# A change to a kernel

A Trainium2 kernel in Tile. Each change is traced through the code before it is run; then its result is given, and at the end why.

## The inputs

From the reference program:

~~~python
D_MODEL = 1024
BATCH = 1
SEQ = 1024
DEPTH = 1
N_MEM = 256
MIX_WIDTH = D_MODEL
ML_HEADS = 4
ML_WIDTH = MIX_WIDTH // 2
ML_HEAD_DIM = ML_WIDTH // ML_HEADS
ML_CHUNK = 64
ML_CONV = 4
SWA_HEAD_DIM = 64
SWA_WIDTH = MIX_WIDTH - ML_WIDTH
SWA_HEADS = SWA_WIDTH // SWA_HEAD_DIM
SWA_KV_HEADS = SWA_HEADS // 4
SWA_GROUP = SWA_HEADS // SWA_KV_HEADS
SWA_KV_WIDTH = SWA_KV_HEADS * SWA_HEAD_DIM
WINDOW = 128
BLOCK = 128
REL_BUCKETS = 32
REL_MAX_DIST = 128
XA_HEADS = 4
XA_HEAD_DIM = D_MODEL // XA_HEADS
D_FF = 256 * ((8 * D_MODEL // 3 + 255) // 256)
FFN_CONV = 3
ALPHA = (2.0 * DEPTH) ** 0.25
BETA = (8.0 * DEPTH) ** -0.25
EPS = 1e-5
IN_SPLITS = (2 * ML_WIDTH, 3 * ML_WIDTH, 4 * ML_WIDTH, 4 * ML_WIDTH + ML_HEADS, 4 * ML_WIDTH + 2 * ML_HEADS, 4 * ML_WIDTH + 2 * ML_HEADS + SWA_WIDTH, 4 * ML_WIDTH + 2 * ML_HEADS + SWA_WIDTH + SWA_KV_WIDTH)
N_IN = IN_SPLITS[-1] + SWA_KV_WIDTH
kernel_name = "hybrid_mlstm_swa_deepnorm_block"
f32 = jnp.float32
def setup_inputs(seed: int = 0) -> dict:
    key = jax.random.key(seed)
    ks = jax.random.split(key, 24)
    nrm = lambda k, shape, s: jax.random.normal(k, shape, f32) * s
    L = DEPTH
    return {
        'x': nrm(ks[0], (BATCH, SEQ, D_MODEL), 1.0),
        'mem': nrm(ks[1], (BATCH, N_MEM, D_MODEL), 1.0),
        'rel_bias': nrm(ks[2], (REL_BUCKETS, SWA_HEADS), 0.5),
        'w_in': nrm(ks[3], (L, D_MODEL, N_IN), D_MODEL ** -0.5),
        'ml_conv_w': nrm(ks[4], (L, ML_CONV, 2 * ML_WIDTH), ML_CONV ** -0.5),
        'ml_conv_b': nrm(ks[5], (L, 2 * ML_WIDTH), 0.02),
        'ml_i_bias': nrm(ks[6], (L, ML_HEADS), 0.1),
        'ml_f_bias': jnp.linspace(3.0, 6.0, ML_HEADS, dtype=f32)[None, :] + nrm(ks[7], (L, ML_HEADS), 0.1),
        'ml_norm_g': 1.0 + nrm(ks[8], (L, ML_WIDTH), 0.05),
        'swa_sinks': nrm(ks[9], (L, SWA_HEADS), 0.5),
        'w_out': nrm(ks[10], (L, MIX_WIDTH, D_MODEL), BETA * MIX_WIDTH ** -0.5),
        'ln1_g': 1.0 + nrm(ks[11], (L, D_MODEL), 0.05),
        'ln1_b': nrm(ks[12], (L, D_MODEL), 0.02),
        'xa_wq': nrm(ks[13], (L, D_MODEL, D_MODEL), D_MODEL ** -0.5),
        'xa_wkv': nrm(ks[14], (L, D_MODEL, 2 * D_MODEL), D_MODEL ** -0.5),
        'xa_wo': nrm(ks[15], (L, D_MODEL, D_MODEL), BETA * D_MODEL ** -0.5),
        'ln2_g': 1.0 + nrm(ks[16], (L, D_MODEL), 0.05),
        'ln2_b': nrm(ks[17], (L, D_MODEL), 0.02),
        'ffn_w_up': nrm(ks[18], (L, D_MODEL, 2 * D_FF), D_MODEL ** -0.5),
        'ffn_conv_w': nrm(ks[19], (L, FFN_CONV, 2 * D_FF), FFN_CONV ** -0.5),
        'ffn_conv_b': nrm(ks[20], (L, 2 * D_FF), 0.02),
        'ffn_w_down': nrm(ks[21], (L, D_FF, D_MODEL), BETA * D_FF ** -0.5),
        'ln3_g': 1.0 + nrm(ks[22], (L, D_MODEL), 0.05),
        'ln3_b': nrm(ks[23], (L, D_MODEL), 0.02),
    }
def setup_inputs(seed=0):
    import zlib
    import numpy as np
    out = dict(_drawn_inputs(seed))
    spreads = {}
    factors = {'ml_conv_b': 8.0,
     'ml_i_bias': 64.0,
     'ml_norm_g': 6.074,
     'swa_sinks': 23.755,
     'ln1_b': 2.748,
     'ln2_b': 2.716,
     'ffn_conv_b': 6.418,
     'ln3_b': 2.912,
     'rel_bias': 3.546}
    for name, (base, spread) in spreads.items():
        noise = np.random.default_rng([zlib.crc32(name.encode()), seed]).standard_normal(out[name].shape)
        drawn = base * np.exp(spread * noise) if base else spread * noise
        out[name] = __import__('jax').numpy.asarray(drawn.astype(out[name].dtype))
    for name, factor in factors.items():
        out[name] = (out[name] * factor).astype(out[name].dtype)
    return out
~~~

## The kernel

This version passes the check below. Parts that the changes do not touch are left out, as marked.

~~~python
from contextlib import ExitStack
import concourse.bass as bass
import concourse.tile as tile
from concourse import mybir
from concourse.masks import make_identity
from concourse._compat import with_exitstack
F32 = mybir.dt.float32
F32R = mybir.dt.float32r
BF16 = mybir.dt.bfloat16
AF = mybir.ActivationFunctionType
ALU = mybir.AluOpType
AX = mybir.AxisListType.X
PSUM = bass.MemoryType.PSUM
P = 128
S = 1024
D = 1024
KT = 8
NM = 256
DFF = 2816
NFT = DFF // P
ALPHA = 2.0 ** 0.25
EPS = 1e-5
NEG = -1.0e30
@with_exitstack
def decoder_layer_kernel(ctx, tc, t, out):
    nc = tc.nc
    MUL, ADD, SUB, MAX, MIN = ALU.mult, ALU.add, ALU.subtract, ALU.max, ALU.min
    const = ctx.enter_context(tc.tile_pool(name="const", bufs=1))
    order = ExitStack()
    if {mybir.EngineType.PE, mybir.EngineType.Activation, mybir.EngineType.DVE, mybir.EngineType.Pool, mybir.EngineType.SP} is None or {mybir.EngineType.PE, mybir.EngineType.Activation, mybir.EngineType.DVE, mybir.EngineType.Pool, mybir.EngineType.SP}:
        order.enter_context(tc.manual_schedule(engines={mybir.EngineType.PE, mybir.EngineType.Activation, mybir.EngineType.DVE, mybir.EngineType.Pool, mybir.EngineType.SP}))
    wp = ctx.enter_context(tc.tile_pool(name="wp", bufs=3))
    act = ctx.enter_context(tc.tile_pool(name="act", bufs=4))
    resp = ctx.enter_context(tc.tile_pool(name="resp", bufs=8))
    sm = ctx.enter_context(tc.tile_pool(name="sm", bufs=4))
    mx = ctx.enter_context(tc.tile_pool(name="mx", bufs=4, space=PSUM))
    stP = ExitStack()
    mo = stP.enter_context(tc.tile_pool(name="mo", bufs=4, space=PSUM))
    clock = [0.0]
    side = []
    def also(gen, first=0.0):
        side.append([gen, clock[0] + first])
        return side[-1]
    def step_of(task):
        try:
            task[1] = clock[0] + next(task[0])
        except StopIteration:
            side.remove(task)
    def tick(us):
        clock[0] += us
        for task in list(side):
            if clock[0] >= task[1]:
                step_of(task)
    def drain(*tasks):
        tasks = tasks or side
        while any(task in side for task in tasks):
            for task in list(tasks):
                if task in side:
                    step_of(task)
    def then(*gens):
        for g in gens:
            yield from g
    def hi_lo(hi, lo, src):
        nc.scalar.copy(hi, src)
        nc.vector.tensor_tensor(lo, in0=src, in1=hi.bitcast(F32), op=SUB)
    cols = lambda *p: [(p + (j,), "w") for j in range(4)]
    wsw = [(("w_cm", i), "w") for i in (4, 0, 1, 2, 3)]
    wqk = [(("w_cm", 5 + i), "w") for i in range(8)]
    plan = cols("w_ta") + wsw + wqk + cols("w_tv") + cols("w_to")
    plan += wsw + cols("w_to") + cols("w_ta") + wqk + cols("w_tv")
    w_out_l = cols("w_out", 0) + cols("w_out", 1)
    plan += w_out_l + cols("wv", 0) + cols("wv", 1) + w_out_l
    plan += [(("wk", i), "m" if i % 2 else "w") for i in range(KT)]
    for h in range(2):
        plan += [(("wq", i), "w") for i in range(KT)] + cols("wo", 0)
        plan += cols("wo", 1)[:3] + [(("wo", 1, 3), "x" if h else "w")]
    for i in range(NFT):
        plan += [(("w_up", 2 * i), "w"), (("w_up", 2 * i + 1), "w"),
                 (("w_down", i), "d" if i < NFT - 2 else "w")]
    pools = {"w": (wp, wp, "whi", "wlo")}
    raws, ready = {}, {}
    used, nraw, nsplit = [0], [0], [0]
    def dram(i):
        ap = t[plan[i][0][0]]
        for j in plan[i][0][1:]:
            ap = ap[j]
        return ap
    def load(n):
        while nraw[0] <= min(n, len(plan) - 1):
            r = nraw[0]
            pool = pools.get(plan[r][1], pools["w"])[0]
            raw = pool.tile([P, 1024], F32, tag="raw", name="raw")
            d = dram(r)
            w = d.shape[1]
            if len(d.shape) == 3:
                w *= d.shape[2]
                nc.sync.dma_start(raw[:, :w].rearrange("p (a b) -> p a b", a=d.shape[1]), d)
            else:
                nc.sync.dma_start(raw[:, :w], d)
            raws[r] = (raw[:, :w], d.shape)
            nraw[0] += 1
    def stage(n):
        while nsplit[0] <= min(n, len(plan) - 1):
            i = nsplit[0]
            load(i + 1)
            raw, shape = raws.pop(i)
            w = raw.shape[1]
            _, pool, th, tl = pools.get(plan[i][1], pools["w"])
            hi = pool.tile([P, 1024], F32R, tag=th, name=th)
            lo = pool.tile([P, 1024], F32R, tag=tl, name=tl)
            hi, lo = hi[:, :w], lo[:, :w]
            nc.scalar.copy(hi, raw)
            eng = nc.gpsimd if plan[i][0][0] in ("w_cm",) and (plan[i][0][0] != "w_cm" or plan[i][0][1] >= 5) else nc.vector
            eng.tensor_tensor(lo, in0=raw, in1=hi.bitcast(F32), op=SUB)
            if len(shape) == 3:
                hi, lo = [v.rearrange("p (a b) -> p a b", a=shape[1]) for v in (hi, lo)]
            ready[i] = (hi, lo)
            nsplit[0] += 1
    def weights(*key, ahead=1):
        i = used[0]
        assert plan[i][0] == key, (plan[i], key)
        used[0] += 1
        stage(i + ahead)
        return ready.pop(i)
    def mm3(ps, ahi, alo, bhi, blo, start, stop):
        nc.tensor.matmul(ps, lhsT=ahi, rhs=bhi, start=start, stop=False)
        nc.tensor.matmul(ps, lhsT=ahi, rhs=blo, start=False, stop=False)
        nc.tensor.matmul(ps, lhsT=alo, rhs=bhi, start=False, stop=stop)
    class Split:
        def __init__(self, pool, tag):
            self.t = [[pool.tile([P, 4, 512], F32R, tag=tag, name=f"a{tag}") for _ in range(2)] for _ in range(2)]
        def hi(self, k, c=slice(None)):
            return self.t[k // 4][0][:, k % 4, c]
        def lo(self, k, c=slice(None)):
            return self.t[k // 4][1][:, k % 4, c]
    class Pair:
        def __init__(self, hi, lo):
            self.h, self.l = hi, lo
        def hi(self, k, c=slice(None)):
            return self.h[:, k, c]
        def lo(self, k, c=slice(None)):
            return self.l[:, k, c]
    def proj_cm(ps, key, x, us=0.65):
        whi, wlo = weights(*key, ahead=2)
        for k in range(KT):
            mm3(ps, whi[:, k, :], wlo[:, k, :], x.hi(k), x.lo(k), k == 0, k == KT - 1)
            tick(us)
    def mm_tiles(n):
        return [mo.tile([P, 512], F32, tag="mo", name="ps") for _ in range(n)]
    def proj_tm(key, x, n, done, nt=4, before=None):
        pss = mm_tiles(nt)
        ws = {}
        us = 0.65 if n > 264 else 0.33
        a, b = range(0, nt // 2), range(nt // 2, nt)
        for j, tts in ((0, a), (1, a), (0, b), (1, b), (2, a), (2, b), (3, a), (3, b)):
            if before:
                before(j, tts is a)
            if j not in ws:
                ws[j] = weights(*key, j, ahead=2 if j != 1 else 0)
            elif (j, tts) == (1, b):
                stage(used[0] + 1)
            for tt in tts:
                for kk in range(2):
                    k, c = 2 * j + kk, slice(tt * P, (tt + 1) * P)
                    mm3(pss[tt][:, :n], x.hi(k, c), x.lo(k, c), ws[j][0][:, kk, :], ws[j][1][:, kk, :],
                        k == 0, k == KT - 1)
                    tick(us)
            if j == 3:
                for tt in tts:
                    done(tt, pss[tt])
    def layer_norm(y, ln, last=0):
        for _ in norm_steps(y, ln, last):
            pass
    def norm_steps(y, ln, last=0):
        st = sm.tile([P, 2, 6], F32, tag="st", name="st")
        for i in range(2):
            nc.vector.bn_stats(st[:, i, :], y[:, i * 512:(i + 1) * 512])
        mv = sm.tile([P, 2], F32, tag="mv", name="mv")
        nc.vector.bn_aggr(mv, st.rearrange("p a b -> p (a b)"))
        rs = sm.tile([P, 2], F32, tag="rs", name="rs")
        nc.gpsimd.tensor_tensor(rs[:, 1:2], in0=mv[:, 1:2], in1=eps_c, op=ADD)
        nc.gpsimd.tensor_tensor(rs[:, 0:1], in0=rs[:, 1:2], in1=mhalf[:, 0:1], op=ALU.pow)
        if last == 2:
            for i in range(2):
                v = slice(i * 512, (i + 1) * 512)
                nc.vector.scalar_tensor_tensor(y[:, v], in0=y[:, v], scalar=mv[:, 0:1], in1=ln[:, 0, v], op0=SUB, op1=MUL)
            for i in range(2):
                v = slice(i * 512, (i + 1) * 512)
                nc.vector.scalar_tensor_tensor(y[:, v], in0=y[:, v], scalar=rs[:, 0:1], in1=ln[:, 1, v], op0=MUL, op1=ADD)
                nc.sync.dma_start(out[7 * P:8 * P, v], y[:, v])
        else:
            nm = sm.tile([P, 1], F32, tag="lnm", name="lnm")
            nc.vector.tensor_scalar(nm, mv[:, 0:1], -1.0, None, MUL)
            nc.scalar.activation(y, y, AF.Identity, bias=nm, scale=1.0)
            yield 1.3
            nc.vector.scalar_tensor_tensor(y, in0=y, scalar=rs[:, 0:1], in1=ln[:, 0, :], op0=MUL, op1=MUL)
            nc.gpsimd.tensor_tensor(y, in0=y, in1=ln[:, 1, :], op=ADD)
    def channel_step(y, dst, tt, jj):
        ps = mx.tile([P, 512], F32, tag="mx", name="tps")
        for k in range(4):
            kk = jj * 4 + k
            nc.tensor.transpose(ps[:, k * P:(k + 1) * P], y[:, kk * P:(kk + 1) * P], ident)
        d = (slice(None), slice(None), slice(tt * P, (tt + 1) * P))
        hi_lo(dst.t[jj][0][d], dst.t[jj][1][d], ps.rearrange("p (k c) -> p k c", k=4))
    def channels(tiles, dst, us):
        for tt in range(4):
            for jj in range(2):
                channel_step(tiles[tt], dst, tt, jj)
                yield us
    def mixed(h, dst, us, first=0):
        for tt in range(first, 4):
            channel_step(h_tiles[4 * h + tt], dst, tt, 0)
            yield us
        for g in range(4):
            hi_lo(dst.hi(4 + g), dst.lo(4 + g), swT[h][g // 2][:, g % 2])
            yield us
    def norms(h, ln, us):
        for tt in range(4):
            yield from norm_steps(y_t[4 * h + tt], ln)
            yield us - 1.3
    def load_ln(i):
        ln = wp.tile([P, 2, D], F32, tag="ln", name="ln", bufs=1)
        nc.sync.dma_start(ln, t[f"ln{i}"])
        return ln
    stA = ExitStack()
    ca = stA.enter_context(tc.tile_pool(name="ca", bufs=1))
    da = stA.enter_context(tc.tile_pool(name="da", bufs=1))
    ta = stA.enter_context(tc.tile_pool(name="ta", bufs=2))
    dr = stA.enter_context(tc.tile_pool(name="dr", bufs=1, space=bass.MemoryType.DRAM))
    kk = [da.tile([P, 5 * P], F32R, name=f"kk{i}") for i in range(2)]
    klo = da.tile([P, 5 * P], F32R, name="klo")
    swv = [da.tile([P, 5, P], F32R, name=f"swv{i}") for i in range(2)]
    halo = da.tile([P, 8, 3], F32, name="halo")
    gat = da.tile([P, 2, 4, 2, 16], F32, name="gat")
    mcol = da.tile([P, 3], F32, name="mcol")
    Cst = da.tile([P, 4, 129], F32, name="Cst")
    h_tiles = [None] * 8
    va_t = [None] * 8
    swT = [None, None]
    y_t = [None] * 8
    def x_raws():
        return [resp.tile([P, 2, 512], F32, tag="res", name="xraw") for j in range(4)]
    def split_x(x, rs, j):
        d = (slice(None), slice(2 * (j % 2), 2 * (j % 2) + 2), slice(None))
        hi_lo(x.t[j // 2][0][d], x.t[j // 2][1][d], rs[j])
    def new_h(h):
        for a in range(2):
            two = resp.tile([P, 2, 512], F32, tag="res", name="ht")
            for b in range(2):
                h_tiles[4 * h + 2 * a + b] = two[:, b, :]
        swT[h] = [resp.tile([P, 2, 512], F32, tag="res", name="swT") for a in range(2)]
    def sw_put(swq, i, ps):
        ks = slice(P, 5 * P)
        for v in range(2):
            a, b = slice(v * 64, v * 64 + 64), slice(64 - v * 64, 128 - v * 64)
            if i < 4:
                nc.scalar.mul(swq[v][a, i, :], ps[a, :], 0.125)
                nc.vector.scalar_tensor_tensor(swq[v][b, i, :], in0=ps[a, :], scalar=0.125,
                                               in1=swq[v][a, i, :].bitcast(F32), op0=MUL, op1=SUB)
            else:
                nc.scalar.copy(kk[v][a, ks], ps[a, :])
                nc.scalar.copy(kk[v][b, ks], ps[a, :])
                nc.vector.tensor_tensor(klo[a, ks], in0=ps[a, :], in1=kk[v][a, ks].bitcast(F32), op=SUB)
    def sw_proj(h, x):
        swq = [da.tile([P, 4, 512], F32R, tag=f"swq{v}", name="swq") for v in range(2)]
        if h == 1:
            for z in (*kk, klo):
                nc.vector.tensor_copy(z[:, 0:P], z[:, 4 * P:5 * P].bitcast(F32))
        for i in (4, 0, 1, 2, 3):
            ps = mm_tiles(1)[0]
            proj_cm(ps, ("w_cm", i), x)
            sw_put(swq, i, ps)
        return swq
    def ta_put(h, tt, ps):
        va = da.tile([P, 4, 129], F32, tag="va", name="va", bufs=5)
        nc.gpsimd.memset(va[:, :, 128:129], 1.0)
        va_t[4 * h + tt] = va
        nc.scalar.copy(va[:, 0, 0:128], ps[:, 0:128])
        hi_lo(swv[0][:, tt + 1, :], swv[1][:, tt + 1, :], ps[:, 128:256])
        for d in range(2):
            nc.vector.tensor_copy(gat[:, :, tt, d, 0:4], ps[:, 256:264].rearrange("p (a b) -> p a b", a=2))
    def tm_a(h, x):
        for z in swv:
            nc.vector.tensor_copy(z[:, 0, :], z[:, 4, :].bitcast(F32))
        proj_tm(("w_ta",), x, 264, lambda tt, ps: ta_put(h, tt, ps))
# ... lines 286 to 288 left out
        pss = mm_tiles(4)
# ... lines 290 to 303 left out
        for tt in range(4):
            ta_put(0, tt, pss[tt])
        return x
    def tm_v(h, x, before=None):
        def done(tt, ps):
            nc.scalar.copy(va_t[4 * h + tt][:, 1:4, 0:128], ps[:, 0:384].rearrange("p (a b) -> p a b", a=3))
        proj_tm(("w_tv",), x, 384, done, before=before)
    def tm_o(h, x, before=None, after=None):
        def done(tt, ps):
            if tt == 2 and after:
                after()
            og = h_tiles[4 * h + tt]
            nc.scalar.activation(og, ps, AF.Tanh, scale=0.5)
            nc.vector.scalar_tensor_tensor(og, in0=og, scalar=1.0, in1=g2, op0=ADD, op1=MUL)
        proj_tm(("w_to",), x, 512, done, before=before)
    def qk_steps(i, ps, dst):
        xc = ta.tile([P, 515], F32, tag="xc", name="xc", bufs=1)
# ... lines 321 to 323 left out
        cv = ta.tile([P, 512], F32, tag="cv", name="cv", bufs=1)
# ... lines 325 to 330 left out
        th = ta.tile([P, 512], F32, tag="th", name="th", bufs=1)
        nc.scalar.activation(th, cv, AF.Tanh, scale=0.5)
        yield 0.65
        nc.vector.scalar_tensor_tensor(dst, in0=th, scalar=1.0, in1=cv, op0=ADD, op1=MUL)
    def qk_proj(h, x):
        qk = [da.tile([P, 4, 512], F32, tag=f"qk{i}", name="qk") for i in range(2)]
        for i in range(8):
            ps = mm_tiles(1)[0]
            proj_cm(ps, ("w_cm", 5 + i), x)
            also(qk_steps(i, ps, qk[i // 4][:, i % 4, :]))
            tick(0)
        return qk
    def swa_logits(h, tt, p, swq):
# ... lines 344 to 346 left out
        lg = mx.tile([P, 2, 256], F32, tag="mx", name="lg")
# ... lines 348 to 352 left out
        L = ta.tile([P, 2, 257], F32, tag="L", name="L", bufs=3)
        nc.gpsimd.tensor_copy(L[:, :, 256], nsnk[:, 2 * p:2 * p + 2])
        nm = sm.tile([P, 2], F32, tag="nm", name="nm")
        sums = sm.tile([P, 2], F32, tag="ssum", name="ssum")
# ... lines 357 to 362 left out
    def swa_exp(h, tt, p, kb, L, nm, sums):
        for b in range(2):
            Lv = L[:, b, kb * P:257]
            nc.scalar.activation(Lv, Lv, AF.Exp, bias=nm[:, b:b + 1], scale=-1.0, accum_out=sums[:, b:b + 1])
    def swa_norm(h, tt, p, kb, L, nm, sums):
        nc.vector.reciprocal(sums, sums)
        for b in range(2):
            Lv = L[:, b, kb * P:256]
            if b < 0:
                nc.scalar.mul(Lv, Lv, sums[:, b:b + 1])
            else:
                nc.vector.tensor_scalar(Lv, Lv, sums[:, b:b + 1], None, MUL)
        return h, tt, p, kb, L
    def swa_turn(h, tt, p, kb, L):
        tp = mx.tile([P, 2, 2, P], F32, tag="mx", name="tp")
        for m in range(kb, 2):
            for b in range(2):
                nc.tensor.transpose(tp[:, m, b, :], L[:, b, m * P:(m + 1) * P], ident)
        pt = [ta.tile([P, 2, 256], F32R, tag=f"pt{v}", name="pt", bufs=1) for v in range(2)]
        tv = tp.rearrange("p m a b -> p m (a b)")
        hi_lo(pt[0][:, kb:, :], pt[1][:, kb:, :], tv[:, kb:, :])
        return h, tt, p, kb, pt
    def swa_values(h, tt, p, kb, pt):
        pv = mx.tile([P, 2, P], F32, tag="mx", name="pv")
        pf = pv.rearrange("p a b -> p (a b)")
        for m in range(kb, 2):
            cc = tt + m
            mm3(pf, swv[0][:, cc, :], swv[1][:, cc, :], pt[0][:, m, :], pt[1][:, m, :], m == kb, m == 1)
        r = slice(64 * (p // 2), 64 * (p // 2) + 64)
        nc.scalar.copy(swT[h][p % 2][r, :, tt * P:(tt + 1) * P], pv[r])
# ... lines 393 to 408 left out
    KC = 0.25 * (P ** -0.5)
    def gates(h, res, us):
        ips = mx.tile([P, 512], F32, tag="mx", name="ips")
        nc.tensor.transpose(ips[:, 0:P], gat[:, 0].rearrange("p a b c -> p (a b c)"), ident)
        nc.tensor.transpose(ips[:, P:2 * P], gat[:, 1].rearrange("p a b c -> p (a b c)"), ident)
        it = ta.tile([P, P], F32, tag="g_i", name="it", bufs=1)
        ft = ta.tile([P, P], F32, tag="g_f", name="ft", bufs=1)
        nc.scalar.activation(it, ips[:, 0:P], AF.Identity, bias=gb[:, 0:1])
        nc.scalar.activation(ft, ips[:, P:2 * P], AF.Identity, bias=gb[:, 1:2])
        e = ta.tile([P, P], F32, tag="g_e", name="e", bufs=1)
        nc.scalar.activation(e, ft, AF.Abs)
        nc.scalar.activation(e, e, AF.Exp, scale=-1.0)
        nc.scalar.activation(e, e, AF.Ln, bias=1.0)
        yield us
        nc.vector.scalar_tensor_tensor(ft, in0=ft, scalar=0.0, in1=e, op0=MIN, op1=SUB)
        bc = ta.tile([P, P], F32, tag="g_b", name="bc", bufs=1)
        nc.vector.tensor_tensor_scan(bc, one_r, ft, 0.0, MUL, ADD)
        R = ta.tile([P, 4, P], F32, tag="g_R", name="R", bufs=1)
        nc.vector.tensor_tensor(R[:, 0, :], in0=it, in1=bc, op=SUB)
        cm = ta.tile([P, P], F32, tag="g_m", name="cm", bufs=1)
# ... lines 429 to 443 left out
        cps = mx.tile([P, 512], F32, tag="mx", name="cps")
        for q in range(4):
            nc.tensor.transpose(cps[:, q * P:(q + 1) * P], R[:, q, :], ident)
        col = ta.tile([P, 4, 4, 4], F32, tag="g_c", name="col", bufs=2)
# ... lines 448 to 450 left out
        for n, src in enumerate((cm, R[:, 1, :])):
            bd = ta.tile([P, 4, P], F32, tag="qw", name="bd", bufs=1)
            nc.vector.tensor_tensor(bd, in0=src.unsqueeze(1).to_broadcast([P, 4, P]),
                                    in1=delta[:, n, :].unsqueeze(2).to_broadcast([P, 4, P]), op=MUL)
            bs = ta.tile([P, 4, P], F32R, tag=f"bs{n}", name="bs", bufs=1)
# ... lines 456 to 461 left out
    def mlstm(h, qk, res, us):
        q, k = qk
        for tt in range(4):
# ... lines 465 to 468 left out
            bps = mx.tile([P, 4, P], F32, tag="mx", name="bps")
            nc.tensor.matmul(bps, lhsT=identb, rhs=maskb, start=True, stop=False)
            nc.tensor.matmul(bps, lhsT=selr[:, tt, :], rhs=bds[0], start=False, stop=True)
            E_ = ta.tile([P, 4, P], F32, tag="E", name="E_", bufs=1)
            for hd in range(4):
                nc.scalar.activation(E_[:, hd, :], bps[:, hd, :], AF.Exp, bias=col[:, 0, tt, hd:hd + 1], scale=1.0)
            sps = mx.tile([P, 4, P], F32, tag="mx", name="sps")
            for hd in range(4):
                nc.tensor.matmul(sps[:, hd, :], lhsT=k[:, hd, cs], rhs=q[:, hd, cs], start=True, stop=True)
            wps = mx.tile([P, 4, P], F32, tag="mx", name="wps")
            nc.tensor.matmul(wps, lhsT=selr[:, tt, :], rhs=bds[1], start=True, stop=True)
            qw = ta.tile([P, 4, P], F32, tag="qw", name="qw", bufs=1)
            nc.vector.tensor_tensor(qw, in0=wps, in1=q[:, :, cs], op=MUL)
            dec = sm.tile([P, 4], F32, tag="dec", name="dec")
            nc.vector.tensor_copy(dec, wps[:, :, 127])
            kps = mx.tile([P, 4, P], F32, tag="mx", name="kps")
            for hd in range(4):
                nc.tensor.transpose(kps[:, hd, :], k[:, hd, cs], ident)
            kw = ta.tile([P, 4, P], F32, tag="kw", name="kw", bufs=1)
# ... lines 488 to 490 left out
            hn = ta.tile([P, 4, P], F32, tag="hn", name="hn", bufs=1)
            nvs = []
            for a in range(2):
                np_ = mx.tile([P, 512], F32, tag="mx", name="np_")
# ... lines 495 to 501 left out
            for a in range(2) if c < 7 else ():
                kvp = mx.tile([P, 512], F32, tag="mx", name="kvp")
# ... lines 504 to 508 left out
            dn = sm.tile([P, 4], F32, tag="dn", name="dn")
            st = sm.tile([P, 4, 6], F32, tag="mst", name="mst")
            mv = sm.tile([P, 4, 2], F32, tag="mmv", name="mmv")
# ... lines 512 to 519 left out
            d2 = sm.tile([P, 4], F32, tag="d2", name="d2")
# ... lines 521 to 534 left out
    def load_res(h):
        for tt in range(4):
            c = 4 * h + tt
            y_t[c] = resp.tile([P, D], F32, tag="res", name="y")
            nc.sync.dma_start(y_t[c], t["x"][c * P:(c + 1) * P, :])
    def add_res(h, tt, ch, ps):
        yv = y_t[4 * h + tt][:, ch * 512:(ch + 1) * 512]
        nc.vector.scalar_tensor_tensor(yv, in0=yv, scalar=ALPHA, in1=ps, op0=MUL, op1=ADD)
    def out_cols(h, wname, x, ch, before=None):
        proj_tm((wname, ch), x, 512, lambda tt, ps: add_res(h, tt, ch, ps), before=before)
    ident = const.tile([P, P], F32, name="ident")
    nc.gpsimd.dma_start(ident, t["ident"])
    eps_c = const.tile([P, 1], F32, name="eps_c")
    nc.gpsimd.memset(eps_c, EPS)
    mhalf = const.tile([P, 4], F32, name="mhalf")
    nc.gpsimd.memset(mhalf, -0.5)
    rb = ta.tile([33, 8], F32, tag="rb", name="rb", bufs=1)
    nc.gpsimd.memset(rb, 1.0)
    nc.gpsimd.dma_start(rb[0:32, :], t["rel_bias"])
    oh = ta.tile([33, 384], F32, tag="xc", name="oh", bufs=1)
    nc.gpsimd.dma_start(oh, t["onehot"])
    gb = ca.tile([P, 2], F32, name="gb")
    nc.gpsimd.dma_start(gb, t["gate_b"])
    mlc = ca.tile([P, 8, 5], F32, name="mlc")
    nc.gpsimd.dma_start(mlc, t["ml_conv"])
    nsnk = ca.tile([P, 8], F32, name="nsnk")
    nc.gpsimd.dma_start(nsnk, t["sinks"])
    delta = ca.tile([P, 3, 4], F32, name="delta")
    nc.gpsimd.dma_start(delta, t["delta"])
    g2 = ca.tile([P, 512], F32, name="g2")
    selr = ca.tile([P, 4, P], F32R, name="selr")
# ... lines 566 to 568 left out
    one_r = ca.tile([P, P], F32, name="one_r")
    nc.gpsimd.memset(one_r, 1.0)
    identb = ca.tile([P, P], BF16, name="identb")
    nc.gpsimd.tensor_copy(identb, ident)
    maskb = ca.tile([P, 4, P], BF16, name="maskb")
# ... lines 574 to 576 left out
    btab = wp.tile([P, 8, 256], F32, tag="ln", name="btab", bufs=1)
    def bias_table():
        ups = mx.tile([P, 512], F32, tag="mx", name="ups")
        nc.tensor.matmul(ups[0:8, 0:384], lhsT=rb, rhs=oh, start=True, stop=True)
        ubs = ta.tile([8, 384], F32, tag="th", name="ubs", bufs=1)
        nc.scalar.copy(ubs, ups[0:8, 0:384])
        ud = dr.tile([8, P, 384], F32, name="ud")
# ... lines 584 to 589 left out
        selw = ta.tile([P, 512], F32, tag="kw", name="selw", bufs=1)
# ... lines 591 to 607 left out
    x1 = []
    def turn_x(j, first):
        if (j, first) == (2, True):
            x1.append(Split(act, "A"))
            for i in range(2):
                split_x(x1[0], rs1, i)
    def turn_rest():
        for i in range(2, 4):
            split_x(x1[0], rs1, i)
    tm_o(0, x, before=turn_x, after=turn_rest)
# ... lines 618 to 622 left out
    tm_o(1, x)
    drain()
    tm_a(1, x)
    also(gates(1, gt1, 5.0))
    s1 = also(swa(1, swq, 3.3), 1.0)
    qk = qk_proj(1, x)
    hT = []
    def turn_h(j, first):
        if (j, first) == (2, True):
            hT.append(Split(act, "A"))
            hT.append(also(mixed(0, hT[0], 1.9)))
    tm_v(1, x, before=turn_h)
    hT, task = hT
    load_res(0)
    also(mlstm(1, qk, gt1, 4.2), 3.0)
    out_cols(0, "w_out", hT, 0, before=lambda j, first: drain(task) if (j, first) == (2, True) else None)
    drain(s1)
    mraw = wp.tile([P, KT, NM], F32, tag="ln", name="mraw", bufs=1)
    nc.sync.dma_start(mraw, t["memT"])
    out_cols(0, "w_out", hT, 1)
    drain()
    stA.close()
    act2 = ctx.enter_context(tc.tile_pool(name="act2", bufs=8))
    fconv = act2.tile([P, 2 * NFT, 4], F32, name="fconv", bufs=1)
    nc.sync.dma_start(fconv, t["fconv"])
    stB = ExitStack()
    wm = stB.enter_context(tc.tile_pool(name="wm", bufs=2))
    pools["m"] = (wm, wm, "whi", "wlo")
    def b_pair(shape, name):
        return Pair(*[act2.tile(shape, F32R, tag="B", name=name) for _ in range(2)])
    mem = b_pair([P, KT, NM], "memT")
    hT = Split(act2, "B")
    for j in range(4):
        c = slice(2 * j, 2 * j + 2)
        hi_lo(mem.h[:, c, :], mem.l[:, c, :], mraw[:, c, :])
        if j < 2:
            channel_step(h_tiles[4 + j], hT, j, 0)
    ln = load_ln(1)
    also(mixed(1, hT, 2.4, 2))
    Vt = b_pair([P, 2, D], "Vt")
    for ch in range(2):
        def put(m, ps):
            ns = slice(ch * 512, (ch + 1) * 512)
            hi_lo(Vt.h[:, m, ns], Vt.l[:, m, ns], ps)
        proj_tm(("wv", ch), mem, 512, put, nt=2)
    drain()
    load_res(1)
    x1T = Split(act, "A")
    also(then(norms(0, ln, 4.5), channels(y_t[0:4], x1T, 2.0)), 1.0)
    for ch in range(2):
        out_cols(1, "w_out", hT, ch)
    drain()
    Kt = b_pair([P, KT, NM], "Kt")
    for i in range(0, KT, 2):
        pss = mm_tiles(2)
        for d in range(2):
            proj_cm(pss[d][:, 0:NM], ("wk", i + d), mem, 0.33)
            hi_lo(Kt.h[:, i + d, :], Kt.l[:, i + d, :], pss[d][:, 0:NM])
    drain()
    stB.close()
    tb = stB.enter_context(tc.tile_pool(name="tb", bufs=1))
    pools["x"] = (wp, tb, "whi", "wlo")
    also(norms(1, ln, 8.0), 2.0)
    def attend(hd, q2, oT, us):
        pT = tb.tile([P, 2, 2, 512], F32R, tag="pT", name="pT")
        prs = []
        for t2 in range(2):
            lg = mx.tile([P, 2, NM], F32, tag="mx", name="xl")
            for a in range(2):
                cs = slice((2 * t2 + a) * P, (2 * t2 + a + 1) * P)
                for d in range(2):
                    mm3(lg[:, a, :], q2[d][:, 0, cs], q2[d][:, 1, cs],
                        Kt.hi(2 * hd + d), Kt.lo(2 * hd + d), d == 0, d == 1)
            nm = sm.tile([P, 2], F32, tag="xnm", name="xnm")
            nc.vector.tensor_reduce(nm, lg, axis=AX, op=MAX, negate=True)
            nc.vector.tensor_scalar(nm, nm, 0.0625, None, MUL)
            pr = tb.tile([P, 2, NM], F32, tag="pr", name="pr", bufs=2)
            su = sm.tile([P, 2], F32, tag="xsu", name="xsu")
            for a in range(2):
                nc.scalar.activation(pr[:, a, :], lg[:, a, :], AF.Exp, bias=nm[:, a:a + 1], scale=0.0625,
                                     accum_out=su[:, a:a + 1])
            prs.append(pr)
            yield 0.65
            nc.vector.reciprocal(su, su)
# ... lines 707 to 709 left out
        for t2 in range(2):
            tp = mx.tile([P, 2, 2, P], F32, tag="mx", name="xtp")
            for m in range(2):
                for a in range(2):
                    nc.tensor.transpose(tp[:, m, a, :], prs[t2][:, a, m * P:(m + 1) * P], ident)
            cs = slice(t2 * 256, t2 * 256 + 256)
            hi_lo(pT[:, 0, :, cs], pT[:, 1, :, cs], tp.rearrange("p m a b -> p m (a b)"))
            yield us
        for d in range(2):
            kt = 2 * hd + d
            vs = slice(kt * P, (kt + 1) * P)
            ps = mx.tile([P, 512], F32, tag="mx", name="xo")
            for m in range(2):
                mm3(ps, Vt.hi(m, vs), Vt.lo(m, vs), pT[:, 0, m, :], pT[:, 1, m, :], m == 0, m == 1)
            hi_lo(oT.hi(kt), oT.lo(kt), ps)
            yield us
    def queries(xT):
        oT = Split(act2, "B")
        for hd in range(4):
            q2 = []
            for d in range(2):
                ps = mm_tiles(1)[0]
                proj_cm(ps, ("wq", 2 * hd + d), xT)
                q = tb.tile([P, 2, 512], F32R, tag="q2", name="q2", bufs=3)
                hi_lo(q[:, 0, :], q[:, 1, :], ps)
                q2.append(q)
            also(attend(hd, q2, oT, 1.5), 0.7)
        return oT
    def settle(j, first):
        if (j, first) == (3, True):
            drain()
    oT = queries(x1T)
    out_cols(0, "wo", oT, 0, before=settle)
    ln = load_ln(2)
    x1T = Split(act, "A")
    also(channels(y_t[4:8], x1T, 2.0))
    out_cols(0, "wo", oT, 1)
    drain()
    also(norms(0, ln, 8.0), 1.0)
    oT = queries(x1T)
    out_cols(1, "wo", oT, 0, before=settle)
    x2T = [Split(act, "A"), None]
    also(channels(y_t[0:4], x2T[0], 1.5))
    def last_cols():
        pss = mm_tiles(4)
        ws = []
        for tt in range(4):
            for j in range(4):
                if tt == 0:
                    ws.append(weights("wo", 1, j, ahead=2 if j < 2 else 0))
                if tt == 3 and j in (1, 2):
                    stage(used[0] + j - 1)
                for kk in range(2):
                    k, c = 2 * j + kk, slice(tt * P, (tt + 1) * P)
                    mm3(pss[tt], oT.hi(k, c), oT.lo(k, c), ws[j][0][:, kk, :], ws[j][1][:, kk, :], k == 0, k == KT - 1)
                    tick(0.65)
            add_res(1, tt, 1, pss[tt])
            if tt == 0:
                x2T[1] = Split(act2, "B")
            also(iter_channels(tt))
            tick(0)
    def iter_channels(tt):
        yield from norm_steps(y_t[4 + tt], ln)
        yield 6.5
        for jj in range(2):
            channel_step(y_t[4 + tt], x2T[1], tt, jj)
            yield 0.6
    last_cols()
    order.close()
    stP.close()
    mm = ctx.enter_context(tc.tile_pool(name="mm", bufs=2, space=PSUM))
    stB.close()
    tf = ctx.enter_context(tc.tile_pool(name="tf", bufs=2))
    dwp = ctx.enter_context(tc.tile_pool(name="dwp", bufs=2))
    pools["d"] = (wp, dwp, "dhi", "dlo")
    ln = load_ln(3)
    def up_half(w, ps2, h):
        for k in range(KT):
            mm3(ps2[:, h, :], w[0][:, k, :], w[1][:, k, :], x2T[h].hi(k), x2T[h].lo(k), k == 0, k == KT - 1)
            tick(0.65)
    def up_conv(i, ps2):
        ps = ps2.rearrange("p a b -> p (a b)")
        u = tf.tile([P, S], F32, tag="u%d" % (i % 2), name="u")
        nc.scalar.activation(u, ps, AF.Identity, bias=fconv[:, i, 3:4], scale=fconv[:, i, 2:3])
        nc.vector.scalar_tensor_tensor(u[:, 1:S], in0=ps[:, 0:S - 1], scalar=fconv[:, i, 1:2],
                                       in1=u[:, 1:S], op0=MUL, op1=ADD)
        nc.vector.scalar_tensor_tensor(u[:, 2:S], in0=ps[:, 0:S - 2], scalar=fconv[:, i, 0:1],
                                       in1=u[:, 2:S], op0=MUL, op1=ADD)
        return u
    NG = NFT // 2
    done = []
    def up_pair(i):
        us, started = [], []
        if i == 0:
            for v in range(2):
                w = weights("w_up", v)
                ps2 = mm.tile([P, 2, 512], F32, tag="mm", name="ups_")
                up_half(w, ps2, 0)
                started.append((w, ps2))
            drain()
        for v in range(2):
            if i:
                w = weights("w_up", 2 * i + v)
                ps2 = mm.tile([P, 2, 512], F32, tag="mm", name="ups_")
                up_half(w, ps2, 0)
            else:
                w, ps2 = started[v]
            up_half(w, ps2, 1)
            us.append(up_conv(2 * i + v, ps2))
            if v == 0:
                nc.scalar.activation(us[0], us[0], AF.Gelu_apprx_tanh)
        ug, uv = us
        nc.gpsimd.tensor_tensor(ug, in0=ug, in1=uv, op=MUL)
        a = act2.tile([P, 2, S], F32R, tag="B", name="ag")
        hi_lo(a[:, 0, :], a[:, 1, :], ug)
        dhi, dlo = weights("w_down", i)
        return a[:, 0, :], a[:, 1, :], dhi, dlo
    def down_group(pairs, first, last):
        n = len(pairs)
        for c in range(8):
            cs = slice(c * P, (c + 1) * P)
            for ch in range(2):
                ns = slice(ch * 512, (ch + 1) * 512)
                ps = mx.tile([P, 512], F32, tag="mx", name="dps")
                for i, (ah, al, dhi, dlo) in enumerate(pairs):
                    mm3(ps, ah[:, cs], al[:, cs], dhi[:, ns], dlo[:, ns], i == 0, i == n - 1)
                yv = y_t[c][:, ns]
                if first:
                    nc.vector.scalar_tensor_tensor(yv, in0=yv, scalar=ALPHA, in1=ps, op0=MUL, op1=ADD)
                else:
                    nc.vector.tensor_tensor(yv, in0=ps, in1=yv, op=ADD)
            if last:
                layer_norm(y_t[c], ln, 2 if c == 7 else 0)
                if c < 7:
                    nc.sync.dma_start(out[cs, :], y_t[c])
    prev = None
    for g in range(NG):
        cur = [up_pair(2 * g), up_pair(2 * g + 1)]
        if prev is not None and g < NG - 1:
            down_group(prev, g == 1, False)
            prev = cur
        elif prev is None:
            prev = cur
    down_group(prev + cur, False, True)
_OUT = ((1024, 1024), "float32")
def _layout(inp):
    import numpy as np
    a = {k: np.asarray(v) for k, v in inp.items()}
    def cm(w):
        n = w.shape[1] // 128
        return w.reshape(8, 128, n, 128).transpose(2, 1, 0, 3)
    def tm(w):
        return w.reshape(4, 2, 128, w.shape[1]).transpose(0, 2, 1, 3)
    def tm2(w):
        return np.stack([tm(w[:, :512]), tm(w[:, 512:])])
    def rows(v):
        return np.broadcast_to(v, (128, v.shape[-1]))
    r = {}
    x = a["x"][0]
# ... lines 869 to 921 left out
def kernel(**inputs):
# ... lines 923 to 928 left out
    for name, a in arrays.items():
        feed[f"in_{name}"] = a
        t[name] = nc.dram_tensor(f"in_{name}", a.shape, mybir.dt.from_np(a.dtype), kind="ExternalInput").ap()
    out = nc.dram_tensor("out_0", _OUT[0], F32, kind="ExternalOutput").ap()
# ... lines 933 to 937 left out
~~~

## The check

Each version is built for the chip and then run in the instruction-level simulator with its race detector on. The run must end, and the outputs must be finite and agree with the reference within bounds. A version can fail by a data race, a semaphore race, a deadlock, NaN or inf, wrong values, a read of memory that it has not written, or a refusal by the build. The simulator fills memory that was never written with NaN and refuses most reads of bytes that still belong to an earlier tile. Tile gives a tile its slot at its first write; tiles of one tag take their slots in the order in which the code first writes them, while other ready work may be reordered; a deadlock over slots is found when the kernel is built. The race detector takes semaphore waits and drains, with what follows from them, as order. Queue order serves between TensorE's matmuls and transposes, except in the row-tile case below; on another engine it does not order a compute instruction's write after an earlier compute instruction's read, whatever the distance. It also counts as data races, when nothing orders them, two engines on one PSUM bank and 32-partition quadrant, reads included; two matmuls from different row tiles of one tiling mode into one bank and quadrant; and two Pool instructions in which different Q7 cores both read or both write the same 16 partitions, the cores being counted from each operand's start partition. A wait on an engine's compute instruction covers its earlier compute instructions. Most reads of SBUF or PSUM bytes last written under another tensor's name are refused, padding included.

## Change 1, to the kernel above

~~~diff
--- before.py
+++ after.py
@@ -26,9 +26,7 @@
     nc = tc.nc
     MUL, ADD, SUB, MAX, MIN = ALU.mult, ALU.add, ALU.subtract, ALU.max, ALU.min
     const = ctx.enter_context(tc.tile_pool(name="const", bufs=1))
-    order = ExitStack()
-    if {mybir.EngineType.PE, mybir.EngineType.Activation, mybir.EngineType.DVE, mybir.EngineType.Pool, mybir.EngineType.SP} is None or {mybir.EngineType.PE, mybir.EngineType.Activation, mybir.EngineType.DVE, mybir.EngineType.Pool, mybir.EngineType.SP}:
-        order.enter_context(tc.manual_schedule(engines={mybir.EngineType.PE, mybir.EngineType.Activation, mybir.EngineType.DVE, mybir.EngineType.Pool, mybir.EngineType.SP}))
+    ctx.enter_context(tc.manual_schedule())
     wp = ctx.enter_context(tc.tile_pool(name="wp", bufs=3))
     act = ctx.enter_context(tc.tile_pool(name="act", bufs=4))
     resp = ctx.enter_context(tc.tile_pool(name="resp", bufs=8))
@@ -75,8 +73,10 @@
         plan += [(("wq", i), "w") for i in range(KT)] + cols("wo", 0)
         plan += cols("wo", 1)[:3] + [(("wo", 1, 3), "x" if h else "w")]
     for i in range(NFT):
-        plan += [(("w_up", 2 * i), "w"), (("w_up", 2 * i + 1), "w"),
-                 (("w_down", i), "d" if i < NFT - 2 else "w")]
+        plan += [(("w_up", 2 * i), "w"), (("w_up", 2 * i + 1), "w")]
+        if i > 1:
+            plan += [(("w_down", i - 2), "d")]
+    plan += [(("w_down", i), "w") for i in (NFT - 2, NFT - 1)]
     pools = {"w": (wp, wp, "whi", "wlo")}
     raws, ready = {}, {}
     used, nraw, nsplit = [0], [0], [0]
@@ -171,10 +171,12 @@
     def layer_norm(y, ln, last=0):
         for _ in norm_steps(y, ln, last):
             pass
-    def norm_steps(y, ln, last=0):
-        st = sm.tile([P, 2, 6], F32, tag="st", name="st")
-        for i in range(2):
-            nc.vector.bn_stats(st[:, i, :], y[:, i * 512:(i + 1) * 512])
+    def norm_steps(y, ln, last=0, nb=0.65):
+        st = sm.tile([P, 3, 6], F32, tag="st", name="st")
+        cuts = (0, 512, 768, 1024) if last == 2 and 0 else (0, 512, 1024)
+        for i, (a, b) in enumerate(zip(cuts, cuts[1:])):
+            nc.vector.bn_stats(st[:, i, :], y[:, a:b])
+        st = st[:, :len(cuts) - 1, :]
         mv = sm.tile([P, 2], F32, tag="mv", name="mv")
         nc.vector.bn_aggr(mv, st.rearrange("p a b -> p (a b)"))
         rs = sm.tile([P, 2], F32, tag="rs", name="rs")
@@ -191,6 +193,7 @@
         else:
             nm = sm.tile([P, 1], F32, tag="lnm", name="lnm")
             nc.vector.tensor_scalar(nm, mv[:, 0:1], -1.0, None, MUL)
+            yield nb
             nc.scalar.activation(y, y, AF.Identity, bias=nm, scale=1.0)
             yield 1.3
             nc.vector.scalar_tensor_tensor(y, in0=y, scalar=rs[:, 0:1], in1=ln[:, 0, :], op0=MUL, op1=MUL)
@@ -217,7 +220,7 @@
     def norms(h, ln, us):
         for tt in range(4):
             yield from norm_steps(y_t[4 * h + tt], ln)
-            yield us - 1.3
+            yield us - 1.3 - 0.65
     def load_ln(i):
         ln = wp.tile([P, 2, D], F32, tag="ln", name="ln", bufs=1)
         nc.sync.dma_start(ln, t[f"ln{i}"])
@@ -657,7 +660,6 @@
         hi_lo(mem.h[:, c, :], mem.l[:, c, :], mraw[:, c, :])
         if j < 2:
             channel_step(h_tiles[4 + j], hT, j, 0)
-    ln = load_ln(1)
     also(mixed(1, hT, 2.4, 2))
     Vt = b_pair([P, 2, D], "Vt")
     for ch in range(2):
@@ -665,10 +667,12 @@
             ns = slice(ch * 512, (ch + 1) * 512)
             hi_lo(Vt.h[:, m, ns], Vt.l[:, m, ns], ps)
         proj_tm(("wv", ch), mem, 512, put, nt=2)
+        if ch == 0:
+            ln = load_ln(1)
     drain()
     load_res(1)
     x1T = Split(act, "A")
-    also(then(norms(0, ln, 4.5), channels(y_t[0:4], x1T, 2.0)), 1.0)
+    also(then(norms(0, ln, 5.5), channels(y_t[0:4], x1T, 1.8)), 1.0)
     for ch in range(2):
         out_cols(1, "w_out", hT, ch)
     drain()
@@ -742,7 +746,7 @@
     out_cols(0, "wo", oT, 0, before=settle)
     ln = load_ln(2)
     x1T = Split(act, "A")
-    also(channels(y_t[4:8], x1T, 2.0))
+    also(channels(y_t[4:8], x1T, 1.8))
     out_cols(0, "wo", oT, 1)
     drain()
     also(norms(0, ln, 8.0), 1.0)
@@ -766,16 +770,15 @@
             add_res(1, tt, 1, pss[tt])
             if tt == 0:
                 x2T[1] = Split(act2, "B")
-            also(iter_channels(tt))
+            also(iter_channels(tt, 1.95))
             tick(0)
-    def iter_channels(tt):
-        yield from norm_steps(y_t[4 + tt], ln)
+    def iter_channels(tt, us):
+        yield from norm_steps(y_t[4 + tt], ln, 0, us)
         yield 6.5
         for jj in range(2):
             channel_step(y_t[4 + tt], x2T[1], tt, jj)
             yield 0.6
     last_cols()
-    order.close()
     stP.close()
     mm = ctx.enter_context(tc.tile_pool(name="mm", bufs=2, space=PSUM))
     stB.close()
@@ -787,70 +790,113 @@
         for k in range(KT):
             mm3(ps2[:, h, :], w[0][:, k, :], w[1][:, k, :], x2T[h].hi(k), x2T[h].lo(k), k == 0, k == KT - 1)
             tick(0.65)
-    def up_conv(i, ps2):
+    def up_conv_half(i, ps2, u, h):
+        o = 512 * h
         ps = ps2.rearrange("p a b -> p (a b)")
-        u = tf.tile([P, S], F32, tag="u%d" % (i % 2), name="u")
+        nc.scalar.activation(u[:, o:o + 512], ps[:, o:o + 512], AF.Identity, bias=fconv[:, i, 3:4],
+                             scale=fconv[:, i, 2:3])
+        for d in (1, 2):
+            a = max(o, d)
+            nc.vector.scalar_tensor_tensor(u[:, a:o + 512], in0=ps[:, a - d:o + 512 - d], scalar=fconv[:, i, 2 - d:3 - d],
+                                           in1=u[:, a:o + 512], op0=MUL, op1=ADD)
+    def last_value(i, w, ps2, ug, a):
+        uv = tf.tile([P, S], F32, tag="u1", name="u")
+        for h in range(2):
+            up_half(w, ps2, h)
+            up_conv_half(i, ps2, uv, h)
+            c = slice(512 * h, 512 * h + 512)
+            nc.vector.tensor_tensor(ug[:, c], in0=ug[:, c], in1=uv[:, c], op=MUL)
+            hi_lo(a[:, 0, c], a[:, 1, c], ug[:, c])
+    def conv_steps(i, ps2, u):
+        ps = ps2.rearrange("p a b -> p (a b)")
         nc.scalar.activation(u, ps, AF.Identity, bias=fconv[:, i, 3:4], scale=fconv[:, i, 2:3])
-        nc.vector.scalar_tensor_tensor(u[:, 1:S], in0=ps[:, 0:S - 1], scalar=fconv[:, i, 1:2],
-                                       in1=u[:, 1:S], op0=MUL, op1=ADD)
-        nc.vector.scalar_tensor_tensor(u[:, 2:S], in0=ps[:, 0:S - 2], scalar=fconv[:, i, 0:1],
-                                       in1=u[:, 2:S], op0=MUL, op1=ADD)
-        return u
-    NG = NFT // 2
-    done = []
+        yield 1.3
+        for d in (1, 2):
+            nc.vector.scalar_tensor_tensor(u[:, d:S], in0=ps[:, 0:S - d], scalar=fconv[:, i, 2 - d:3 - d],
+                                           in1=u[:, d:S], op0=MUL, op1=ADD)
+        yield 3.9
+    def gate_steps(i, ps2, u):
+        yield from conv_steps(i, ps2, u)
+        nc.scalar.activation(u, u, AF.Gelu_apprx_tanh)
+    def value_steps(i, ps2, u, ug, a):
+        yield from conv_steps(i, ps2, u)
+        nc.gpsimd.tensor_tensor(ug, in0=ug, in1=u, op=MUL)
+        yield 2.6
+        nc.scalar.copy(a[:, 0, :], ug)
+        yield 1.3
+        nc.vector.tensor_tensor(a[:, 1, :], in0=ug, in1=a[:, 0, :].bitcast(F32), op=SUB)
     def up_pair(i):
-        us, started = [], []
+        w = [None, None]
+        pss = [None, None]
+        us = [None, None]
+        a = act2.tile([P, 2, S], F32R, tag="B", name="ag")
+        def half(v, h):
+            if h == 0:
+                w[v] = weights("w_up", 2 * i + v, ahead=2 if i or v == 0 else 0)
+                pss[v] = mm.tile([P, 2, 512], F32, tag="mm", name="ups_")
+            up_half(w[v], pss[v], h)
+        def rest(v):
+            us[v] = tf.tile([P, S], F32, tag=f"u{v}", name="u")
+            also(value_steps(2 * i + 1, pss[1], us[1], us[0], a) if v else gate_steps(2 * i, pss[0], us[0]))
+            tick(0)
         if i == 0:
+            half(0, 0)
+            half(1, 0)
+            drain()
             for v in range(2):
-                w = weights("w_up", v)
-                ps2 = mm.tile([P, 2, 512], F32, tag="mm", name="ups_")
-                up_half(w, ps2, 0)
-                started.append((w, ps2))
-            drain()
-        for v in range(2):
-            if i:
-                w = weights("w_up", 2 * i + v)
-                ps2 = mm.tile([P, 2, 512], F32, tag="mm", name="ups_")
-                up_half(w, ps2, 0)
-            else:
-                w, ps2 = started[v]
-            up_half(w, ps2, 1)
-            us.append(up_conv(2 * i + v, ps2))
-            if v == 0:
-                nc.scalar.activation(us[0], us[0], AF.Gelu_apprx_tanh)
-        ug, uv = us
-        nc.gpsimd.tensor_tensor(ug, in0=ug, in1=uv, op=MUL)
-        a = act2.tile([P, 2, S], F32R, tag="B", name="ag")
-        hi_lo(a[:, 0, :], a[:, 1, :], ug)
-        dhi, dlo = weights("w_down", i)
-        return a[:, 0, :], a[:, 1, :], dhi, dlo
+                half(v, 1)
+                stage(used[0] + v)
+                rest(v)
+            return a
+        half(0, 0)
+        half(0, 1)
+        rest(0)
+        if i < NFT - 1:
+            half(1, 0)
+            half(1, 1)
+            rest(1)
+        else:
+            w = weights("w_up", 2 * i + 1, ahead=2)
+            ps2 = mm.tile([P, 2, 512], F32, tag="mm", name="ups_")
+            last_value(2 * i + 1, w, ps2, us[0], a)
+        return a
     def down_group(pairs, first, last):
         n = len(pairs)
         for c in range(8):
             cs = slice(c * P, (c + 1) * P)
             for ch in range(2):
-                ns = slice(ch * 512, (ch + 1) * 512)
                 ps = mx.tile([P, 512], F32, tag="mx", name="dps")
-                for i, (ah, al, dhi, dlo) in enumerate(pairs):
-                    mm3(ps, ah[:, cs], al[:, cs], dhi[:, ns], dlo[:, ns], i == 0, i == n - 1)
-                yv = y_t[c][:, ns]
-                if first:
-                    nc.vector.scalar_tensor_tensor(yv, in0=yv, scalar=ALPHA, in1=ps, op0=MUL, op1=ADD)
+                for b in range(2) if last and c == 7 and ch == 1 else (None,):
+                    v = slice(ch * 512, (ch + 1) * 512) if b is None else slice(512 + 256 * b, 768 + 256 * b)
+                    w = slice(0, 512) if b is None else slice(256 * b, 256 * b + 256)
+                    for i, (a, (dhi, dlo)) in enumerate(pairs):
+                        mm3(ps[:, w], a[:, 0, cs], a[:, 1, cs], dhi[:, v], dlo[:, v], i == 0, i == n - 1)
+                        tick(0.65 if b is None else 0.33)
+                    yv = y_t[c][:, v]
+                    if first:
+                        nc.vector.scalar_tensor_tensor(yv, in0=yv, scalar=ALPHA, in1=ps[:, w], op0=MUL, op1=ADD)
+                    else:
+                        nc.vector.tensor_tensor(yv, in0=ps[:, w], in1=yv, op=ADD)
+            if last:
+                if c == 7:
+                    drain()
+                    layer_norm(y_t[c], ln, 2)
                 else:
-                    nc.vector.tensor_tensor(yv, in0=ps, in1=yv, op=ADD)
-            if last:
-                layer_norm(y_t[c], ln, 2 if c == 7 else 0)
-                if c < 7:
-                    nc.sync.dma_start(out[cs, :], y_t[c])
-    prev = None
-    for g in range(NG):
-        cur = [up_pair(2 * g), up_pair(2 * g + 1)]
-        if prev is not None and g < NG - 1:
-            down_group(prev, g == 1, False)
-            prev = cur
-        elif prev is None:
-            prev = cur
-    down_group(prev + cur, False, True)
+                    also(last_norm(c))
+                    tick(0)
+    def last_norm(c):
+        yield from norm_steps(y_t[c], ln, 0, 1.3)
+        nc.sync.dma_start(out[c * P:(c + 1) * P, :], y_t[c])
+    acts, downs = [], []
+    for i in range(NFT):
+        acts.append(up_pair(i))
+        if i > 1:
+            downs.append(weights("w_down", i - 2, ahead=2 if i < NFT - 1 else 1))
+        if i % 2 and 1 < i < NFT - 1:
+            down_group([(acts[j], downs[j]) for j in (i - 3, i - 2)], i == 3, False)
+    downs += [weights("w_down", NFT - 2, ahead=1), weights("w_down", NFT - 1, ahead=0)]
+    drain()
+    down_group([(acts[j], downs[j]) for j in range(NFT - 4, NFT)], False, True)
 _OUT = ((1024, 1024), "float32")
 def _layout(inp):
     import numpy as np
~~~

### Trace

1. The diff, hunk by hunk.
   - `manual_schedule()` now spans the kernel; `order.close()` is gone.
   - Plan: `w_down i-2` follows `w_up` pair i; the last two `w_down` come at the end under tag "w".
   - `norm_steps`: `st` becomes [P,3,6], and there is a new `yield nb`; `norms` pays 0.65 back.
   - `load_ln(1)` moves after the first `wv` half; paces become 5.5 and 1.8.
   - `iter_channels` takes 1.95.
   - FFN: convolution, gelu, product and split become side tasks (tags u0, u1, B, mm); `last_value` works by 512-column halves; `down_group` runs at odd i, with a half-bank split at c=7, ch=1; the final norms become side tasks.

2. Is `manual_schedule()` without `engines` legal? The removed test `is None or` treats None as a valid setting beside the full set. The printed lines show nothing against it.

3. Statistics tile. `last == 2 and 0` is false, so cuts are (0,512,1024), and `st[:, :2, :]` is what `bn_aggr` reads. Row 2 is neither written nor read. Growth is about 32 B in each of four slots.

4. `load_ln(1)`. Its slot (tag "ln", one buffer) held `mraw`, and the four `hi_lo` reads of `mraw` are all emitted before the `wv` loop. The first reader, `norms(0, ln, 5.5)`, comes later. Closed.

5. `load_ln(3)` under strict order. Does it block SP in a cycle? At tt=3, `also(iter_channels(3, 1.95))` and `tick(0)` emit only the statistics, with ln2 bound; the ln2 reads come 1.95 and 3.25 later, inside `up_half(0)`. So the ln3 DMA precedes those reads in code and holds SP. Number the plan from `w_up 0` = 0. Entries 0 and 1 were staged in `last_cols` by `stage(used[0] + j - 1)`, and `load(i + 1)` fetched raw 2 before ln3. `half(0,0)` stages entry 2 from that raw; only the load of entry 3 waits behind ln3. The ACT, DVE and Pool work that reads ln2 needs nothing from entry 3. No cycle.

6. Plan against use. Entries: pair i≥2 at 3i-2 and 3i-1, `w_down i-2` at 3i; pair 21 at 61 and 62, d19 at 63, d20 at 64, d21 at 65. The main loop takes them in that order, so the assert in `weights` holds.

7. `whi`/`wlo`, three slots; pair i takes numbers 2i and 2i+1.
   - i=0: `ahead=2` stages number 2 over `wo` j=2, already read; `stage(used[0] + 1)` stages number 3 over number 0 after `half(0,1)`.
   - i=3: entry 8 stages entry 10 (number 8) over number 5, done; d1 stages entry 11 (number 9) over number 6, read by `half(0,·)`.
   - i=21: `ahead=2` stages d20 (number 44) over 41; afterwards d21 (45) goes over 42. Both were read earlier in PE order.

8. `dhi`/`dlo`, two slots. d(i-2) is staged at the start of `up_pair(i)`. At i=4, d2 replaces d0, read by `down_group` at i=3. At i=21, d19 replaces d17, read at i=19. Closed.

9. Tag B, eight slots. `x2T[1]` keeps four until pair 21 and the `oT` slots serve `a`. a0..a3 fill them; a4 is first written in `up_pair(4)`, after the i=3 group read a0 and a1. At the end a18..a21 are live: four. Coverage: i=3 takes (0,1) with ALPHA, i=19 takes (16,17), the final call 18..21. Each once.

10. Are the `a` tiles written, in code order, before the matmuls read them? `value_steps` ends about 9.1 after `rest(1)`; `up_pair(i-1)` alone ticks 20.8 before the group reads a(i-2). Before the final group stands `drain()`. Closed.

11. `mm`, two slots of two banks. Pair i+1's gate tile needs the `conv_steps` reads of pair i's gate, emitted by 1.3 to 1.95 after `rest(0)`, during the value halves. The value tile's readers are emitted during the next gate halves. PE waits only on earlier code.

12. Gelu before product, ordinary pairs. Gelu is emitted 5.2 or a tick or two more after `rest(0)`; the Pool product about 5.2 after `rest(1)`, which is at least 5.2 later. Closed for i<21.

13. Pair 21 is tighter. After `rest(0)` at clock T, `last_value` runs eight ticks of 0.65 and then multiplies `ug[:, 0:512]` directly. Gelu needs waits of 1.3 and 3.9, exactly 5.2. Could rounding push it to a ninth tick, past the product? That would give wrong values.
    - T: the projections sum to about 530 (the clock in the left-out first phase is inferred from the plan); 21 pairs at 20.8 plus 10.4 add 447; nine groups at 20.8 add 187. T is about 1165, between 1024 and 2048, so a double's unit is u = 2^-42.
    - 0.65·2^42 has fractional part 0.6, so a tick rounds up to q units, with 0.65 = (q - 0.4)u.
    - 1.3 rounds to 2q-1 units, met at tick 2. 3.9 is 6q-2.4, rounded to 6q-2, met six ticks later.
    - Gelu is therefore emitted at tick 8, inside `up_half`, before `up_conv_half`. The margin to 1024 is about 140, more than `ta_first` could plausibly account for. It holds.

14. `last_value` shapes. h=0, d=1: `ps[:, 0:511]` into `u[:, 1:512]`. h=1, d=2: `ps[:, 510:1022]` into `u[:, 512:1024]`. The convolution is the same, with every column of `uv` written by ACT first. DVE takes one PSUM tensor input here.

15. Half-bank split. At c=7, ch=1, both halves share one `ps`. The second `start=True` clears bits for the whole bank, but the first group is finished and, as the Trainium skill's PSUM page states, data is not cleared. DVE's read of columns 0:256 against PE's write of 256:512 meets in one bank; Tile serializes two engines on one bank of a tensor, and the add is emitted first. Slices `512+256b:768+256b` match.

16. Final norms. `last_norm(c)` starts after both ch adds; its DMA follows the Pool add in the generator. At c=7, `drain()` empties the rest, then `layer_norm(…, 2)` stores row 7. `ln` is ln3 there.

17. `x2T`: `half(0,0)` and `half(1,0)` read only `x2T[0]`, whose eight channel steps fit in the 20.8 of `last_cols`; `drain()` completes `x2T[1]` before `half(0,1)`.

18. Weighing. The deciding lines are printed, except the early clock. Slots, order and coverage close. The riskiest new access is the product in `last_value` on `ug[:, 0:512]`, which stands after gelu only because `tick(0.65)` at k=7 releases it, as step 13 computes. The whole-kernel strict order at `load_ln(3)` comes second and has no cycle. The forecast is that the version passes.

Verdict before the run: it passes the check (chance of passing: 85 in 100).

### Result

The version passed the check.

## Why change 1 passed

A near version deadlocked:

~~~text
DeadlockException: Deadlock detected!
Tile whi_7020 (needed by I-7022, InstTensorCopy from kernel.py::112) is waiting for a slot of tag 'whi' (without tag= or offset=, a tile's tag is its name) of pool 'wp' (bufs=3); all of that tag's slots are held by whi_6914, whi_6927, whi_6972.
Tile raw_7195 (needed by I-7196, InstDMACopy from kernel.py::99) is waiting for a slot of tag 'raw' (without tag= or offset=, a tile's tag is its name) of pool 'wp' (bufs=3); all of that tag's slots are held by raw_6970, raw_7018, raw_7132.
If the tiles on a line above must be live at the same time, raise bufs= for their tag or give some of them another tag.
  line 978, in kernel: with tile.TileContext(nc) as tc:
~~~

From that version to this one:

~~~diff
--- before.py
+++ after.py
@@ -833,5 +833,5 @@
         def half(v, h):
             if h == 0:
-                w[v] = weights("w_up", 2 * i + v, ahead=2)
+                w[v] = weights("w_up", 2 * i + v, ahead=2 if i or v == 0 else 0)
                 pss[v] = mm.tile([P, 2, 512], F32, tag="mm", name="ups_")
             up_half(w[v], pss[v], h)
@@ -846,4 +846,5 @@
             for v in range(2):
                 half(v, 1)
+                stage(used[0] + v)
                 rest(v)
             return a
~~~

Pair 0 computes `half(0, 0)` and `half(1, 0)`, then runs `drain()`, and only afterwards `half(0, 1)`, which reads `w_up` 0 a second time and also needs `x2T[1]`. Tag `whi` in `wp` has three slots. The first `weights` call stages `w_up` 2, so `w_up` 0, 1 and 2 fill them.

In the near version the second call also had `ahead=2`. It staged `w_up` 3, whose `hi` copy on ACT needs `w_up` 0's slot. The message fits: `whi_7020` (I-7022, InstTensorCopy) waits while `whi_6914`, `whi_6927` and `whi_6972` hold the tag; `raw_7195` is likely the queue behind it. ACT keeps program order under `manual_schedule()`. The `hi_lo` copies filling `x2T[1]` for tt=3 come from 9.75 after its statistics, that copy at 5.2, so they stand behind it. `half(0, 1)` then never runs and `w_up` 0 is never freed.

Here `ahead=2 if i or v == 0 else 0` stages nothing at that point, and `stage(used[0] + v)` with v=1 stages `w_up` 3 after `half(1, 1)`. In the earlier passing kernel the second call used `ahead=1`, and the next entry was `w_down` 0 under `dhi`. The slot rule comes from the message, the order from the code.

On a chip. No chip run of this version is shown, and a pass in the simulator leaves that open.

The trace in hindsight. The forecast was right. Step 7 decided it: it puts `w_up` 3 in `w_up` 0's slot only after `half(0,1)`, and step 17 has `drain()` complete `x2T[1]` before that half. The trace did not join the two into the ACT cycle that the near version met, and step 18 ranked the gelu timing first.

Step 5 is false in "the ln2 reads come 1.95 and 3.25 later": at 1.95 comes `nc.scalar.activation`, which reads no `ln`; both `ln` reads come at 3.25. Its conclusion stands. Step 9 is false in "a4 is first written in `up_pair(4)`": only the `tile()` call is there, and the first write, the ACT copy in `value_steps`, is emitted about 7.8 after `rest(1)`, inside `up_pair(5)`; that is later still, so the slot argument holds. Step 11 is inexact in "during the next gate halves": for odd i from 3 to 19 the value tile's last readers are emitted in the ticks of `down_group`, which is also earlier code.

Step 13 recounts to tick 8; its early clock rested partly on the left-out `ta_first`. The pass settles that doubt and step 2's on `manual_schedule()` without `engines`, for the build and simulator.

To carry over. When a change stages weights further ahead in a program-ordered kernel, check that the slot's old tile has had its last read emitted, and that nothing this read needs queues on the same engine behind the staging copy.
